# A change to a kernel

A Trainium2 kernel in raw Bass. Each change is traced through the code before it is run; then its result is given, and at the end why.

## The inputs

From the reference program:

~~~python
D_MODEL = 1024
BATCH = 1
SEQ = 2048
DEPTH = 1
CHUNK = 64
HEAD_DIM = 64
EPS = 1e-6
SWA_Q_HEADS = 8
SWA_KV_HEADS = 2
SWA_GROUP = SWA_Q_HEADS // SWA_KV_HEADS
WINDOW = 128
WINDOW_CHUNKS = WINDOW // CHUNK
SB_HEADS = 8
SB_BLOCK = 128
NUM_BUCKETS = 32
MAX_DISTANCE = 128
N_GROUPS = 4
EXPERTS_PER_GROUP = 8
N_EXPERTS = N_GROUPS * EXPERTS_PER_GROUP
TOP_K = 2
D_EXPERT = 512
ROW_BLOCK = 128
A_Q_WIDTH = SWA_Q_HEADS * HEAD_DIM
A_KV_WIDTH = SWA_KV_HEADS * HEAD_DIM
B_WIDTH = SB_HEADS * HEAD_DIM
N_BRANCH = 2
IN_WIDTHS = [A_Q_WIDTH, A_KV_WIDTH, A_KV_WIDTH, B_WIDTH, B_WIDTH, B_WIDTH, N_BRANCH * D_MODEL]
IN_WIDTH = sum(IN_WIDTHS)
IN_SPLITS = [int(v) for v in np.cumsum(IN_WIDTHS)[:-1]]
kernel_name = "hybrid_swa_stickbreak_hmoe_block"
_drawn_inputs = setup_inputs
def setup_inputs(seed: int = 0) -> dict:
    key = jax.random.key(seed)
    ks = jax.random.split(key, 20)
    f32 = jnp.float32
    nrm = lambda k, shape, scale: jax.random.normal(k, shape, f32) * scale
    return {
        "x": nrm(ks[0], (BATCH, SEQ, D_MODEL), 1.0),
        "norm_mix_g": 1.0 + nrm(ks[1], (DEPTH, D_MODEL), 0.02),
        "w_in": nrm(ks[2], (DEPTH, D_MODEL, IN_WIDTH), D_MODEL ** -0.5),
        "b_gate": nrm(ks[3], (DEPTH, N_BRANCH * D_MODEL), 0.02),
        "qa_norm_g": 1.0 + nrm(ks[4], (DEPTH, HEAD_DIM), 0.02),
        "ka_norm_g": 1.0 + nrm(ks[5], (DEPTH, HEAD_DIM), 0.02),
        "sinks": nrm(ks[6], (DEPTH, SWA_Q_HEADS), 0.5),
        "rel_bias_table": nrm(ks[7], (NUM_BUCKETS, SWA_Q_HEADS), 0.1),
        "w_proj_a": nrm(ks[8], (DEPTH, A_Q_WIDTH, D_MODEL), A_Q_WIDTH ** -0.5),
        "w_proj_b": nrm(ks[9], (DEPTH, B_WIDTH, D_MODEL), B_WIDTH ** -0.5),
        "w_out": nrm(ks[10], (DEPTH, D_MODEL, D_MODEL), D_MODEL ** -0.5),
        "norm_ffn_g": 1.0 + nrm(ks[11], (DEPTH, D_MODEL), 0.02),
        "w_group": nrm(ks[12], (DEPTH, D_MODEL, N_GROUPS), D_MODEL ** -0.5),
        "b_group": nrm(ks[13], (DEPTH, N_GROUPS), 0.01),
        "w_router": nrm(ks[14], (DEPTH, D_MODEL, N_EXPERTS), D_MODEL ** -0.5),
        "b_router": nrm(ks[15], (DEPTH, N_GROUPS, EXPERTS_PER_GROUP), 0.01),
        "w1": nrm(ks[16], (DEPTH, N_EXPERTS, D_MODEL, D_EXPERT), D_MODEL ** -0.5),
        "w3": nrm(ks[17], (DEPTH, N_EXPERTS, D_MODEL, D_EXPERT), D_MODEL ** -0.5),
        "w2": nrm(ks[18], (DEPTH, N_EXPERTS, D_EXPERT, D_MODEL), D_EXPERT ** -0.5),
    }
def setup_inputs(seed=0):
    import zlib
    import numpy as np
    out = dict(_drawn_inputs(seed))
    spreads = {}
    factors = {'b_gate': 5.142,
     'qa_norm_g': 8.0,
     'ka_norm_g': 7.195,
     'sinks': 8.0,
     'rel_bias_table': 3.117,
     'b_group': 14.067,
     'b_router': 4.218}
    for name, (base, spread) in spreads.items():
        noise = np.random.default_rng([zlib.crc32(name.encode()), seed]).standard_normal(out[name].shape)
        drawn = base * np.exp(spread * noise) if base else spread * noise
        out[name] = __import__('jax').numpy.asarray(drawn.astype(out[name].dtype))
    for name, factor in factors.items():
        out[name] = (out[name] * factor).astype(out[name].dtype)
    return out
~~~

## The kernel

This version passes the check below. Parts that the changes do not touch are left out, as marked.

~~~python
from contextlib import ExitStack
import numpy as np
import concourse.bass as bass
from concourse import mybir
F32 = mybir.dt.float32
F32R = mybir.dt.float32r
BF16 = mybir.dt.bfloat16
I32 = mybir.dt.int32
ACT = mybir.ActivationFunctionType
ALU = mybir.AluOpType
AX = mybir.AxisListType
P = 128
D = 1024
S = 2048
KD = D // P
NT = S // P
TC = 512
NC_ = S // TC
# ... lines 19 to 26 left out
NE = 32
GR = 4
EG = NE // GR
F = 512
KF = F // P
MAXB = 2 * S // P + NE
TRASH = S
OUT_ROWS = S + P
def passes3(nc, out, w_hi, w_lo, x_hi, x_lo, first, last):
    nc.tensor.matmul(out, w_hi, x_hi, start=first, stop=False)
# ... lines 37 to 39 left out
    def __init__(self, eng, sem, base=0):
        self.eng, self.sem, self.base, self.n = eng, sem, base, 0
# ... lines 42 to 45 left out
def norm_and_values(nc, x, g, ident_d, wv_d, hT_hi, hT_lo, vhl, stage, next_tiles, next_in, stored):
    with ExitStack() as c:
        sb = lambda n, s, d=F32: c.enter_context(nc.sbuf_tensor(n, s, d))
        used = []
        def sem(n):
            used.append(c.enter_context(nc.semaphore(n)))
            return used[-1]
# ... lines 53 to 108 left out
        def _(act):
            nc.scalar.preload_act_table(ACT.Sqrt)
            act.wait_ge(eps_set, 1)
            def square(n):
# ... lines 113 to 119 left out
                nc.scalar.activation(rms[:, v:v + 1], ssq[:, v:v + 1], ACT.Sqrt,
                                     scale=1.0 / D, bias=eps[:, :]).then_inc(rms_ready, 1)
# ... lines 122 to 146 left out
        def _(dve):
            def normalise(n):
# ... lines 149 to 156 left out
                nc.vector.scalar_tensor_tensor(h[:, v, :], xt[:, n % NX, :], rstd[:, v:v + 1], g_bc[:, :],
                                               ALU.mult, ALU.mult).then_inc(h_ready, 1)
            def take_lo(n):
                dve.wait_ge(hi_done, n + 1)
                t, cols = n // 4, slice(n % 4 * P, (n % 4 + 1) * P)
                nc.vector.tensor_tensor(hT_lo[t][:, :, cols], pt[:, n % 2, :, :], hT_hi[t][:, :, cols],
                                        ALU.subtract).then_inc(lo_done, 1)
            def split_wv(q):
                dve.wait_ge(wv_rounded, q + 1)
                nc.vector.tensor_tensor(wv_lo[:, 2 * q:2 * q + 2, :], wv[:, q % 2, :, :],
                                        wv_hi[:, 2 * q:2 * q + 2, :], ALU.subtract).then_inc(wv_split, 1)
            def split_v(n):
                dve.wait_ge(v_rounded, n + 1)
                nc.vector.tensor_tensor(vo[:, n % 2, :, 1, :], pv[:, n % 2, :, :], vo[:, n % 2, :, 0, :],
                                        ALU.subtract).then_inc(v_split, 1)
# ... lines 172 to 185 left out
        def _(pe):
# ... lines 187 to 194 left out
            def values(n):
# ... lines 196 to 198 left out
                t, rows = n // 4, slice(n % 4 * P, (n % 4 + 1) * P)
# ... lines 200 to 211 left out
def projection_and_banded_attention(nc, w_tiles, hT_hi, hT_lo, projF, qk_hi, qk_lo, hT_d, table, onehot, bias_z,
# ... lines 213 to 225 left out
    with ExitStack() as c:
        sb = lambda n, s, d=F32: c.enter_context(nc.sbuf_tensor(n, s, d))
        used = []
        def sem(n):
            used.append(c.enter_context(nc.semaphore(n)))
            return used[-1]
# ... lines 232 to 257 left out
        mx, negm, sneg = sb("ba_mx", [P, 8]), sb("ba_negm", [P, 8]), sb("ba_sneg", [P, 8])
# ... lines 259 to 289 left out
        def _(sp):
# ... lines 291 to 293 left out
            def store_unit(m):
                t, cols = tile_of(m), slice(m % NC_ * TC, (m % NC_ + 1) * TC)
                if m < FIRST:
                    sp.wait_ge(out_hi, m + 1)
                    sp.dma_start(projF[t, :, cols], o_hi[:, m % 2, :].bitcast(F32)).then_inc(stored[m % 2], 16)
                else:
                    sp.wait_ge(out_lo, m - FIRST + 1)
                    sp.dma_start(qk_hi[t - NF, :, cols], o_hi[:, m % 2, :].bitcast(F32)).then_inc(stored[m % 2], 16)
                    sp.dma_start(qk_lo[t - NF, :, cols], o_lo[:, m % 2, :].bitcast(F32)).then_inc(stored[m % 2], 16)
# ... lines 303 to 312 left out
            for h2 in range(2):
                half = slice(h2 * CHUNK, (h2 + 1) * CHUNK)
# ... lines 315 to 334 left out
        def _(pool):
            for half in range(2):
                pool.dma_start(tab[half * NB:(half + 1) * NB, :], table).then_inc(tab_in, 16)
# ... lines 338 to 343 left out
            pool.dma_start(bias_z.rearrange("h (i r) -> h i r", r=ZP),
                           line[:, :].unsqueeze(1).to_broadcast([8, CHUNK, ZP])).then_inc(line_stored, 16)
# ... lines 346 to 348 left out
            for h2 in range(2):
                half = slice(h2 * CHUNK, (h2 + 1) * CHUNK)
# ... lines 351 to 380 left out
        def _(act):
# ... lines 382 to 400 left out
            def rstd(n):
                act.wait_ge(ssq_done, n + 1)
                nc.scalar.activation(lnq[:, :, :], ps_q[:, :, :], ACT.Ln, scale=1.0 / HD,
                                     bias=eps[:, :]).then_inc(act_step, 1)
                nc.scalar.activation(lnk[:, :], ps_k, ACT.Ln, scale=1.0 / HD, bias=eps[:, :]).then_inc(act_step, 1)
# ... lines 406 to 408 left out
                nc.scalar.activation(rq[:, :, :], lnq[:, :, :], ACT.Exp, scale=-0.5).then_inc(act_step, 1)
                nc.scalar.activation(rk[:, :], lnk[:, :], ACT.Exp, scale=-0.5).then_inc(r_ready, 1)
# ... lines 411 to 462 left out
        def _(dve):
            chain = Chain(dve, dve_step)
            def tab_steps():
# ... lines 466 to 469 left out
                nc.vector.tensor_tensor(pair[NB:, :], tab[NB:, :], tab_hi[NB:, :], ALU.subtract).then_inc(tab_split, 1)
# ... lines 471 to 473 left out
            def split_w(t):
                dve.wait_ge(w_rounded, t + 1)
                nc.vector.tensor_tensor(wl[:, t % 2, :, :], w[:, t % 2, :, :], wh[:, t % 2, :, :],
                                        ALU.subtract).then_inc(w_split, 1)
            def take_low(m):
                if m >= FIRST:
                    dve.wait_ge(out_hi, m + 1)
                    nc.vector.tensor_tensor(o_lo[:, m % 2, :], ps[:, m % 2, :], o_hi[:, m % 2, :],
                                            ALU.subtract).then_inc(out_lo, 1)
                if m % NC_ == 1 and m >= NC_ and tile_of(m) + 1 < NTL:
                    split_w(tile_of(m) + 1)
            def norms(n):
# ... lines 486 to 489 left out
                for cc in range(2):
                    own = slice(cc * CHUNK, (cc + 1) * CHUNK)
                    nc.vector.scalar_tensor_tensor(qn[:, cc, :, :], q[:, u, :, own], gq[:, :],
                                                   rq[:, :, own], ALU.mult, ALU.mult)
                nc.vector.scalar_tensor_tensor(kn[:, :], k[:, u, :], gk[:, :], rk[:, :],
                                               ALU.mult, ALU.mult).then_inc(qk_ready, 1)
            def take_scores(n):
                dve.wait_ge(scored, n + 1)
                for g in range(2):
                    for cc in range(2):
                        b = bias_end if n == N - 1 and cc else bias
                        ins = nc.vector.scalar_tensor_tensor(
                            s[:, n % 2, cc, 2 * g:2 * g + 2, :], ps_s[:, g, cc, :, :], HD ** -0.5,
                            b[:, 2 * g:2 * g + 2, :], ALU.mult, ALU.add)
                ins.then_inc(s_ready, 1)
            def maxima(n):
                dve.wait_ge(s_ready, n + 1)
                sinks_all = sink[:, :, :].rearrange("p c t -> p (c t)")
                chain(nc.vector.tensor_reduce(mx[:, :], s[:, n % 2, :, :, :].rearrange("p c t s -> p (c t) s"),
                                              AX.X, ALU.max))
                chain(nc.vector.tensor_tensor(mx[:, :], mx[:, :], sinks_all, ALU.max))
                chain(nc.vector.tensor_scalar(negm[:, :], mx[:, :], -1.0, None, ALU.mult))
                nc.vector.tensor_tensor(sneg[:, :], negm[:, :], sinks_all, ALU.add).then_inc(max_ready, 1)
            def probs(n):
                dve.wait_ge(exp_done, n + 1)
                chain(nc.vector.tensor_tensor(den[:, :], rowsum[:, :], esink[:, :], ALU.add))
                chain(nc.vector.reciprocal(rden[:, :], den[:, :]))
                nc.vector.tensor_tensor(e[:, :, :], e[:, :, :],
                                        rden[:, :].unsqueeze(2).to_broadcast([P, 8, P]), ALU.mult) \
# ... lines 519 to 526 left out
            nc.vector.tensor_tensor(wl[:, 0, 0:KD // 2, :], w[:, 0, 0:KD // 2, :], wh[:, 0, 0:KD // 2, :],
                                    ALU.subtract).then_inc(first_split, 1)
            dve.wait_ge(w_rounded, 1)
            nc.vector.tensor_tensor(wl[:, 0, KD // 2:KD, :], w[:, 0, KD // 2:KD, :], wh[:, 0, KD // 2:KD, :],
                                    ALU.subtract).then_inc(w_split, 1)
# ... lines 532 to 563 left out
        def _(pe):
# ... lines 565 to 601 left out
            def scores(n):
# ... lines 603 to 605 left out
                for cc in range(2):
                    for pr in range(2):
                        for g in range(2):
                            rows = slice(g * HD, (g + 1) * HD)
# ... lines 610 to 659 left out
def stick_breaking_and_gates(nc, qk_hi, qk_lo, vhl, h0_hi, h0_lo, hT_d, w, w_in, wg_tiles, wg_d, b_gate, ident_d, neg_ident, mask_d,
# ... lines 661 to 665 left out
    OFF = [P * r if ch == g else 0 for _, g, ch, r in UNITS]
# ... lines 667 to 701 left out
    with ExitStack() as c:
        sb = lambda n, s, d=F32: c.enter_context(nc.sbuf_tensor(n, s, d))
        sem = lambda n: c.enter_context(nc.semaphore(n))
# ... lines 705 to 720 left out
        ps_y = c.enter_context(nc.psum_tensor("sb_psy", [P, TC], F32))
        ps_g = c.enter_context(nc.psum_tensor("sb_psg", [P, 2, TC], F32))
# ... lines 723 to 743 left out
        def _(sp):
            def load_head(h, cols=slice(0, S), parts=range(6)):
                u, t = h % 2, h // 2
                half = slice(u * HD, (u + 1) * HD)
                done = first_in if cols.stop == TC else head_in[u]
                whole = ((qs, 0, qk_hi, t), (qs, HD, qk_lo, t), (kh, 0, qk_hi, t + 4), (kh, HD, qk_hi, t + 4),
                         (kl, 0, qk_lo, t + 4), (kl, HD, qk_lo, t + 4))
                for i in parts:
                    dst, rows, src, tile = whole[i]
                    sp.dma_start(dst[rows:rows + HD, u, cols].bitcast(F32), src[tile, half, cols]).then_inc(done, 16)
# ... lines 754 to 785 left out
            load_head(0, slice(0, TC))
            sp.dma_start(bias[:, :], b_gate).then_inc(bias_in, 16)
            load_head(0, slice(TC, S))
# ... lines 789 to 830 left out
        def _(act):
            def sigmoids(j):
# ... lines 833 to 835 left out
                nc.scalar.activation(sig[:, j % 5, 0:width], z[:, j % 3, 0:width], ACT.Sigmoid, scale=HD ** -0.5)
                nc.scalar.activation(z[:, j % 3, 0:width], z[:, j % 3, 0:width], ACT.Sigmoid, scale=-HD ** -0.5) \
# ... lines 838 to 849 left out
            def take_gate(it):
# ... lines 851 to 856 left out
                nc.scalar.activation(go[:, it % 2, :], ps_g[:, it % 2, :], ACT.Sigmoid,
                                     bias=bias[:, n:n + 1]).then_inc(g_read, 1)
            def round_w(n, pc):
                part = slice(pc * KD // 2, (pc + 1) * KD // 2)
# ... lines 861 to 864 left out
                nc.scalar.copy(w_hi[:, n % 2, part, :], w[:, n % 2, part, :]).then_inc(w_rounded, 1)
            def take_y2(n):
# ... lines 867 to 869 left out
                nc.scalar.copy(y2[:, :], ps_y[HD:P, :]).then_inc(y2_done, 1)
# ... lines 871 to 890 left out
        def _(dve):
            def scan(j):
                _, g, ch, r = UNITS[j]
                width, first = TC - OFF[j], ch % 2 * TC + OFF[j]
# ... lines 895 to 902 left out
                nc.vector.tensor_tensor_scan(R[:, r, first + 1:first + width + 1], z[:, j % 3, 0:width],
                                             zeros[:, 0:width], start, ALU.mult, ALU.max).then_inc(scan_done, 1)
            def take_lo(j):
                q, r = divmod(j, 4)
                b0 = OFF[j] // P
                part = (slice(None), q % 2, slice(b0, 4), slice(r * P, (r + 1) * P))
                unit(dve, hi_done, j)
                nc.vector.tensor_tensor(aT_lo[part], ps_t[:, j % 2, b0 * P:TC].rearrange("p (b s) -> p b s", s=P),
                                        aT_hi[part], ALU.subtract).then_inc(lo_done, 1)
            def take_y(n):
# ... lines 913 to 915 left out
                nc.vector.tensor_tensor(y[:, n % 2, :], ps_y[0:HD, :], y2[:, :], ALU.add).then_inc(y_read, 1)
            def split_w(n, pc):
                part = slice(pc * KD // 2, (pc + 1) * KD // 2)
                dve.wait_ge(w_rounded, 2 * n + pc + 1)
                nc.vector.tensor_tensor(w_lo[:, n % 2, part, :], w[:, n % 2, part, :], w_hi[:, n % 2, part, :],
                                        ALU.subtract).then_inc(w_split, 1)
# ... lines 922 to 944 left out
        def _(pool):
# ... lines 946 to 952 left out
            for j in range(NU):
                _, g, ch, r = UNITS[j]
                width, first = TC - OFF[j], ch % 2 * TC + OFF[j]
                unit(pool, scan_done, j)
                nc.gpsimd.tensor_tensor(sig[:, j % 5, 0:width], sig[:, j % 5, 0:width],
                                        R[:, r, first:first + width], ALU.mult).then_inc(a_done, 1)
        @block.tensor
        def _(pe):
            def scores(j):
# ... lines 962 to 970 left out
                cols = slice(ch * TC + OFF[j], (ch + 1) * TC)
                t = 4 * g + r
                q_t = qs[:, u, P * t:P * (t + 1)]
                nc.tensor.matmul(z[:, j % 3, 0:width], q_t, kh[:, u, cols], start=True, stop=False)
                if ch == g:
                    nc.tensor.matmul(z[:, j % 3, 0:P], nident[:, :], mask[:, :], start=False, stop=False)
                nc.tensor.matmul(z[:, j % 3, 0:width], q_t, kl[:, u, cols], start=False, stop=True) \
# ... lines 978 to 985 left out
            def product(q):
# ... lines 987 to 995 left out
                for b in range(3, -1, -1):
                    cols = slice(0, (b + 1) * P if ch == g else TC)
                    for part in (aT_hi, aT_lo):
                        last = nc.tensor.matmul(ps_y[:, cols], v[:, u, 4 * ch + b, :], part[:, q % 2, b, cols],
                                                start=ch == g and b == 3 and part is aT_hi,
                                                stop=ch == NC_ - 1 and b == 0 and part is aT_lo)
                last.then_inc(quad_done, 1)
            def gate_group(m):
# ... lines 1004 to 1015 left out
                last = passes3(nc, ps_g[:, it % 2, :], w_hi[:, it % 2, k, :], w_lo[:, it % 2, k, :],
# ... lines 1017 to 1030 left out
def merge_and_output_projection(nc, yaT, ybT, gates, wp_tiles, wo_d, x, g2, wr_d, ident_d, h2_d, out, logits, cst_d, cst, b_all, b_bc,
# ... lines 1032 to 1034 left out
    NO = D // P
    NR = GR + NE
# ... lines 1037 to 1040 left out
    READ = [2 + n * 5 // 4 for n in range(NO + 1)]
    def piece(wp, wo, i):
        return wp[:, i, :, :].rearrange("p k c -> p (k c)") if i < NO else wo[:, i - NO, :]
    with ExitStack() as c:
        sb = lambda n, s, d=F32: c.enter_context(nc.sbuf_tensor(n, s, d))
        sem = lambda n: c.enter_context(nc.semaphore(n))
# ... lines 1047 to 1080 left out
        def _(sp):
# ... lines 1082 to 1128 left out
            sp.dma_start(cst[:, :], cst_d).then_inc(routing_in, 16)
# ... lines 1130 to 1137 left out
        def _(pool):
            nc.gpsimd.memset(eps[:, :], EPS).then_inc(prep, 1)
            pool.wait_ge(w_split, NW - 2)
            for n in range(NT):
                here = slice(n * P, (n + 1) * P)
# ... lines 1143 to 1155 left out
        def _(act):
# ... lines 1157 to 1175 left out
            def norm(n):
# ... lines 1177 to 1182 left out
                nc.scalar.activation(rms[:, :], ssq[:, :], ACT.Sqrt, scale=1.0 / D, bias=eps[:, :]).then_inc(rms_ready, 1)
            def take_h2T(n, hf):
# ... lines 1185 to 1187 left out
                part = slice(hf * KD // 2, (hf + 1) * KD // 2)
                nc.scalar.copy(h2T[:, part, :], ps_t[:, part, :]).then_inc(h2T_ready, 1)
# ... lines 1190 to 1217 left out
        def _(dve):
            def split_w(i):
                dve.wait_ge(w_rounded, i + 1)
                nc.vector.tensor_tensor(piece(wp_lo, wo_lo, i), rows[i % NS], piece(wp_hi, wo_hi, i),
                                        ALU.subtract).then_inc(w_split, 1)
            def split_y(ch, br):
                dve.wait_ge(y_rounded, 2 * ch + br + 1)
                src = y_first if (ch, br) == (0, 1) else y[:, :, :]
                nc.vector.tensor_tensor(y_lo[:, br, :, :], src, y_hi[:, br, :, :], ALU.subtract).then_inc(y_split, 1)
            def weigh(u):
# ... lines 1228 to 1230 left out
                nc.vector.tensor_tensor(ga[:, v, :, :], ps_m[:, u % 3, :, :], ga[:, v, :, :], ALU.mult).then_inc(weighted, 1)
                dve.wait_ge(weighted, u + 1)
                nc.vector.tensor_tensor(ga[:, v, 0, :], ga[:, v, 0, :], ga[:, v, 1, :], ALU.add).then_inc(m_ready, 1)
            def split_m(u):
                ch, n = divmod(u, NO)
                dve.wait_ge(m_rounded, u + 1)
                nc.vector.tensor_tensor(m_lo[:, ch % 2, n, :], ga[:, u % NGS, 0, :], m_hi[:, ch % 2, n, :],
                                        ALU.subtract).then_inc(m_split, 1)
            def norm(n):
                dve.wait_ge(mm_done, n + 1)
                dve.wait_ge(x_in, (n + 1) * 16)
                nc.vector.tensor_tensor(x1, ps[:, :], x1, ALU.add).then_inc(x1_done, 1)
# ... lines 1243 to 1245 left out
                nc.vector.scalar_tensor_tensor(h2, x1, rstd[:, :], g_bc[:, :], ALU.mult, ALU.mult).then_inc(h2_ready, 1)
            def take_logits(n):
# ... lines 1248 to 1250 left out
                nc.vector.tensor_tensor(logits[:, n, :], ps_l[:, 0:NR], b_bc[:, :], ALU.add).then_inc(l_read, 1)
# ... lines 1252 to 1265 left out
            for ch in range(NCH):
# ... lines 1267 to 1269 left out
                for v in range(2):
                    n = 2 * ch + v
                    norm(n)
                    if ch + 1 < NCH:
                        first = (ch + 1) * NO + 4 * v
                        for u in range(first, first + 4):
                            weigh(u)
                            if u > first:
                                split_m(u - 1)
                            if u == first + 1 and n:
                                take_logits(n - 1)
                        split_m(first + 3)
# ... lines 1282 to 1285 left out
        def _(pe):
# ... lines 1287 to 1299 left out
            def half(n, hf):
                ch, part = n // 2, slice(n % 2 * P, (n % 2 + 1) * P)
                cols = slice(hf * TC, (hf + 1) * TC)
                if hf == 0 and n:
                    pe.wait_ge(x1_done, n)
                for k in range(KD):
# ... lines 1306 to 1309 left out
                    last = passes3(nc, ps[:, cols], m_hi[:, ch % 2, k, part], m_lo[:, ch % 2, k, part],
                                   wo_hi[:, k, cols], wo_lo[:, k, cols], k == 0, k == KD - 1)
# ... lines 1312 to 1349 left out
C_IOTA, C_REV4, C_REV8, C_THR, C_TOK, C_TRI, C_ONES, C_TRASH, C_TRASH1 = 0, 128, 132, 140, 156, 172, 300, 428, 429
CW = 430
NPC = KD + KF
BT = MAXB + 3
def routing_and_experts(nc, logits, cst, h2_d, w_pieces, ident_d, out, stage):
    with ExitStack() as c:
        sb = lambda n, s, d=F32: c.enter_context(nc.sbuf_tensor(n, s, d))
        sem = lambda n: c.enter_context(nc.semaphore(n))
        HF, HK, QP = F // 2, KF // 2, KD // 2
        NR, NA, GA = GR + NE, 2 * NT, 8
        idx_all, w_all = sb("idx_all", [P, BT], I32), sb("w_all", [P, MAXB + 1])
        blk_tab, ident = sb("blk_tab", [1, 2 * NE], I32), sb("ex_ident", [P, P])
        wr = sb("ex_w", [P, NPC, D])
        wu_hi, wu_lo = sb("ex_wu_hi", [P, KD, D], F32R), sb("ex_wu_lo", [P, KD, D], F32R)
        wd_hi, wd_lo = sb("ex_wd_hi", [P, 2, KF, D], F32R), sb("ex_wd_lo", [P, 2, KF, D], F32R)
        xg, y = (stage[:, v, :, :].rearrange("p k c -> p (k c)") for v in range(2))
# ... lines 1366 to 1368 left out
        w_rows = sb("ex_w_rows", [P, 1])
        ix_x, ix_y = sb("ex_ix_x", [P, 1], I32), sb("ex_ix_y", [P, 1], I32)
        O = sb("rt_O", [P, NT, NE], BF16)
        tri, ones = sb("rt_tri", [P, P], BF16), sb("rt_ones", [P, P], BF16)
        w, vals = sb("rt_w", [P, 2, NT]), sb("rt_vals", [P, 2, NT, 3], F32R)
        tg = lambda ap, t=NT: ap.rearrange("p (t e) -> p t e", t=t)
        OH = [y[:, k * NT * NE:(k + 1) * NT * NE].rearrange("p (t g e) -> p t g e", t=NT, g=GR) for k in range(2)]
        wide, sel = s[:, :, :].rearrange("p a c -> p (a c)"), g[:, :, :].rearrange("p a c -> p (a c)")
        es, es2, key8, oh0 = (tg(sel[:, i * P:(i + 1) * P]) for i in range(4))
# ... lines 1378 to 1404 stand in the diff
        x_in, x_turned, x_rounded, x_split = (sem("ex_x_" + n) for n in ("in", "turned", "rounded", "split"))
        ix_x_ready, ix_y_ready = sem("ex_ix_x_ready"), sem("ex_ix_y_ready")
        pool_order = sem("ex_pool_order")
        s_ready, g_ready = sem("ex_s_ready"), sem("ex_g_ready")
        g_turned, g_rounded, g_split = sem("ex_g_turned"), sem("ex_g_rounded"), sem("ex_g_split")
        y_clear, y_read = sem("ex_y_clear"), sem("ex_y_read")
        added, y_free = sem("ex_added"), sem("ex_y_free")
        block = c.enter_context(nc.Block())
        iota = cst[:, C_IOTA:C_IOTA + P]
        bc = lambda ap, shape: ap.to_broadcast(shape)
        def bounds(eng, e):
            first = eng.value_load(blk_tab[0:1, bass.ds(e, 1)], min_val=0, max_val=MAXB - 1)
            end = eng.value_load(blk_tab[0:1, bass.ds(e + NE, 1)], min_val=1, max_val=MAXB)
            return first, end
        def all_experts(eng, up_weights, rows):
            def one(e, u, more=True):
                first, end = bounds(eng, e)
                with eng.Fori(first, end) as b:
                    rows(b, first, e, u, more)
                if more:
                    up_weights(e + 1, end)
            with eng.Fori(0, NE // 2 - 1) as i:
                for u in range(2):
                    one(i * 2 + u, u)
            one(NE - 2, 0)
            one(NE - 1, 1, more=False)
        def total(eng):
            return eng.value_load(blk_tab[0:1, 2 * NE - 1:2 * NE], min_val=NE, max_val=MAXB)
        @block.sync
        def _(sp):
# ... lines 1435 to 1438 left out
                sp.dma_start(wr[:, j, :], w_pieces[bass.ds(e * NPC + j, 1), :, :]
                             .rearrange("a p c -> p (a c)")).then_inc(w_in[j], 16)
            def up(e):
                for j in range(KD):
                    sp.wait_ge(up_split, e * KD + (j + 1))
                    load(e + 1, j)
            for j in range(KD):
                sp.wait_ge(up_split, j + 1)
                sp.dma_start(wr[:, j, :], w_pieces[NPC + j, :, :]).then_inc(w_in[j], 16)
# ... lines 1448 to 1454 stand in the diff
                for k in range(KF):
                    load(e + 2, KD + k)
                up(e + 1)
        @block.gpsimd
        def _(pool):
            nc.gpsimd.sem_inc(y_free, 1)
            def fetch(b):
                nc.gpsimd.tensor_copy(ix_x[:, :], idx_all[:, bass.ds(b + 1, 1)]).then_inc(ix_x_ready, 1)
                pool.wait_ge(ix_x_ready, b + 1)
                nc.gpsimd.sem_inc(pool_order, 1)
                nc.gpsimd.indirect_dma_start(xg[:, :], None, h2_d,
                                             bass.IndirectOffsetOnAxis(ap=ix_x[:, 0:1], axis=0)) \
                    .then_inc(x_in, 16)
            def add(b):
                nc.gpsimd.tensor_copy(ix_y[:, :], idx_all[:, bass.ds(b, 1)]).then_inc(ix_y_ready, 1)
                nc.gpsimd.tensor_copy(w_rows[:, :], w_all[:, bass.ds(b, 1)]).then_inc(ix_y_ready, 1)
                pool.wait_ge(ix_y_ready, b * 2 + 2)
                pool.wait_ge(y_read, b + 1)
# ... lines 1473 to 1479 stand in the diff
            fetch(1)
            n = total(pool)
            with pool.Fori(0, n) as b:
                add(b)
                pool.wait_ge(x_turned, b + 2)
                fetch(b + 2)
                pool.wait_ge(added, b * 16 + 16)
                nc.gpsimd.sem_inc(y_free, 1)
            add(n)
            pool.wait_ge(added, n * 16 + 16)
            pool.wait_ge(x_in, n * 16 + 32)
        @block.scalar
        def _(act):
# ... lines 1493 to 1498 stand in the diff
            def first_down(k):
                act.wait_ge(w_in[KD + k], 16)
                nc.scalar.copy(wd_hi[:, 0, k, :], wr[:, KD + k, :]).then_inc(down_rounded, 1)
            act.wait_ge(exp_in, 1)
            nc.scalar.activation(gs, gs, ACT.Exp).then_inc(exp_out, 1)
            first_up(0)
            first_up(1)
            act.wait_ge(exp_in, 2)
            nc.scalar.activation(ed, ed, ACT.Exp).then_inc(exp_out, 1)
            nc.scalar.preload_act_table(ACT.Silu)
            for j in range(2, KD):
                first_up(j)
# ... lines 1511 to 1515 left out
            def up_weights(e, first):
                for j in range(KD):
                    act.wait_ge(w_in[j], e * 16 + 16)
                    act.wait_ge(up_used, first * KD + (j + 1))
                    nc.scalar.copy(wu_hi[:, j, :], wr[:, j, :]).then_inc(up_rounded, 1)
            def down_weights(e, u, b=None, lo=0, hi=KF):
                for k in range(lo, hi):
# ... lines 1523 to 1525 left out
                    nc.scalar.copy(wd_hi[:, u, k, :], wr[:, KD + k, :]).then_inc(down_rounded, 1)
            def rows(b, first, e, u, more):
# ... lines 1528 to 1530 left out
                def round_g(h):
                    act.wait_ge(g_turned, b * 2 + (h + 1))
                    nc.scalar.copy(g_hi[:, h * HK:(h + 1) * HK, :].rearrange("p k r -> p (k r)"),
                                   ps_g[:, h, 0:HF]).then_inc(g_rounded, 1)
# ... lines 1535 to 1540 left out
                    down_weights(e + 1, 1 - u, b, 2, 3)
                silu(1)
                round_x(b + 1)
                round_g(1)
                if more:
                    down_weights(e + 1, 1 - u, b, 3, 4)
            def take_y(b):
                act.wait_ge(block_done, b + 1)
                act.wait_ge(ix_y_ready, b * 2 + 2)
                act.wait_ge(y_free, b + 1)
# ... lines 1551 to 1562 stand in the diff
            E = logits[:, :, GR:NR].rearrange("p t (g e) -> p t g e", g=GR)
            by_group = wide.rearrange("p (t g e) -> p t g e", t=NT, g=GR)
            by_expert = wide.rearrange("p (t e) -> p t e", t=NT)
            def first_max(out1h, src, m, key, kmax, rev, width):
                ch(V.tensor_reduce(m, src, AX.X, ALU.max))
                ch(V.tensor_tensor(key, src, bc(m.unsqueeze(2), [P, NT, width]), ALU.is_equal))
                ch(V.tensor_tensor(key, key, bc(rev.unsqueeze(1), [P, NT, width]), ALU.mult))
                ch(V.tensor_reduce(kmax, key, AX.X, ALU.max))
                ch(V.tensor_tensor(out1h, key, bc(kmax.unsqueeze(2), [P, NT, width]), ALU.is_equal))
            first_max(ohg, G, gm, key4, gk, cst[:, C_REV4:C_REV4 + GR], GR)
            V.tensor_tensor(gs, G, bc(gm.unsqueeze(2), [P, NT, GR]), ALU.subtract).then_inc(exp_in, 1)
            ch(V.tensor_tensor(by_group, E, bc(ohg.unsqueeze(3), [P, NT, GR, EG]), ALU.mult))
            ch(V.tensor_reduce(es, by_group.rearrange("p t g e -> p t e g"), AX.X, ALU.add))
            rev8 = cst[:, C_REV8:C_REV8 + EG]
            first_max(oh[0], es, mx0, key8, gk, rev8, EG)
            ch(V.scalar_tensor_tensor(es2, oh[0], -3.0e38, es, ALU.mult, ALU.add))
            first_max(oh[1], es2, mx1, key8, gk, rev8, EG)
            V.tensor_tensor(ed, mx1, mx0, ALU.subtract).then_inc(exp_in, 1)
            for k in range(2):
                ch(V.tensor_tensor(OH[k], bc(ohg.unsqueeze(3), [P, NT, GR, EG]),
                                   bc(oh[k].unsqueeze(2), [P, NT, GR, EG]), ALU.mult))
            flat = [OH[k].rearrange("p t g e -> p t (g e)") for k in range(2)]
            V.tensor_tensor(O[:, :, :], flat[0], flat[1], ALU.add).then_inc(O_ready, 1)
            trash, trash1 = cst[:, C_TRASH:C_TRASH + 1], cst[:, C_TRASH1:C_TRASH1 + 1]
            dve.wait_ge(exp_out, 2)
            ch(V.tensor_reduce(gsum, gs, AX.X, ALU.add))
            ch(V.reciprocal(gtop, gsum))
# ... lines 1590 to 1602 stand in the diff
                ch(V.tensor_tensor(by_expert, dest, flat[k], ALU.mult))
                ch(V.tensor_reduce(d[:, k * NT:(k + 1) * NT], by_expert, AX.X, ALU.add))
            ch(V.tensor_copy(di, d))
# ... lines 1606 to 1642 stand in the diff
            def up_weights(e, first):
                for j in range(KD):
                    dve.wait_ge(up_rounded, e * KD + (j + 1))
                    nc.vector.tensor_tensor(wu_lo[:, j, :], wr[:, j, :], wu_hi[:, j, :],
                                            ALU.subtract).then_inc(up_split, 1)
            def down_piece(n, u, k):
                dve.wait_ge(down_rounded, n * KF + (k + 1))
                nc.vector.tensor_tensor(wd_lo[:, u, k, :], wr[:, KD + k, :], wd_hi[:, u, k, :],
                                        ALU.subtract).then_inc(down_split, 1)
            def first_up(j):
                dve.wait_ge(up_rounded, j + 1)
                nc.vector.tensor_tensor(wu_lo[:, j, :], wr[:, j, :], wu_hi[:, j, :], ALU.subtract).then_inc(up_split, 1)
            def rows(b, first, e, u, more):
                def gate(h):
                    dve.wait_ge(s_ready, b * 2 + (h + 1))
                    nc.vector.tensor_tensor(g[:, h, :], ps_h[:, h, 1, :], s[:, h, :], ALU.mult).then_inc(g_ready, 1)
                def split_g(h):
                    dve.wait_ge(g_rounded, b * 2 + (h + 1))
                    part = slice(h * HK, (h + 1) * HK)
                    nc.vector.tensor_tensor(g_lo[:, part, :].rearrange("p k r -> p (k r)"), ps_g[:, h, 0:HF],
                                            g_hi[:, part, :].rearrange("p k r -> p (k r)"),
                                            ALU.subtract).then_inc(g_split, 1)
                gate(0)
                if more:
                    down_piece(b + 1, 1 - u, 0)
                    down_piece(b + 1, 1 - u, 1)
                split_g(0)
                if more:
                    down_piece(b + 1, 1 - u, 2)
                gate(1)
                split_x(b + 1)
                split_g(1)
# ... lines 1675 to 1687 stand in the diff
            nc.tensor.sem_inc(up_used, KD)
            nc.tensor.sem_inc(block_done, 1)
            pe.wait_ge(sums_ready, 1)
            pe.wait_ge(O_ready, 1)
            for t in range(NT):
                last = nc.tensor.matmul(ps_c[:, 0:NE], ones[:, :], O[:, t, :], start=t == 0, stop=t == NT - 1)
            last.then_inc(counted, 1)
            nc.tensor.matmul(ps_r, tri[:, :], O[:, :, :], start=True, stop=False)
            for t in range(NT - 1):
                last = nc.tensor.matmul(ps_r[:, t + 1:, :], ones[:, :],
                                        O[:, t, :].unsqueeze(1).to_broadcast([P, NT - 1 - t, NE]),
# ... lines 1699 to 1708 stand in the diff
            pe.wait_ge(ident_in, 16)
            def turn_x(b):
                pe.wait_ge(x_in, b * 16 + 16)
                for k in range(KD):
                    last = nc.tensor.transpose(ps_x[:, k, :], xg[:, k * P:(k + 1) * P], ident[:, :])
                last.then_inc(x_turned, 1)
            def rows(b, first, e, u, more):
                def up(h, lo, hi):
                    for q in range(lo, hi):
                        j = h * QP + q
                        pe.wait_ge(up_split, e * KD + (j + 1))
                        for k in (2 * q, 2 * q + 1):
                            cols = slice((k % 2) * F, (k % 2 + 1) * F)
                            last = passes3(nc, ps_h[:, h, :, :].rearrange("p a c -> p (a c)"), x_hi[:, k, :],
                                           x_lo[:, k, :], wu_hi[:, j, cols], wu_lo[:, j, cols], k == 0, k == KD - 1)
                        last.then_inc(up_used, 1)
                def turn_g(h):
                    pe.wait_ge(g_ready, b * 2 + (h + 1))
                    for k in range(HK):
                        last = nc.tensor.transpose(ps_g[:, h, k * P:(k + 1) * P], g[:, h, k * P:(k + 1) * P], ident[:, :])
                    last.then_inc(g_turned, 1)
                def down(k):
                    pe.wait_ge(down_split, first * KF + (k + 1))
                    for m in range(2):
                        cols = slice(m * TC, (m + 1) * TC)
                        last = passes3(nc, ps_y[:, cols], g_hi[:, k, :], g_lo[:, k, :], wd_hi[:, u, k, cols],
                                       wd_lo[:, u, k, cols], k == 0, k == KF - 1)
# ... lines 1736 to 1739 left out
                up(1, 0, QP // 2)
                turn_g(0)
                up(1, QP // 2, QP)
                turn_x(b + 1)
                turn_g(1)
                pe.wait_ge(g_split, b * 2 + 1)
                pe.wait_ge(y_read, b + 1)
                down(0)
                down(1)
# ... lines 1749 to 1756 stand in the diff
    with ExitStack() as c:
        dram = lambda n, s: nc.dram_tensor(n, s, F32, kind="Internal").ap()
        projF = dram("projF", [NF, P, SPAD])
        qk_hi, qk_lo = dram("qk_hi", [NQK, P, S]), dram("qk_lo", [NQK, P, S])
        gates = dram("gates", [NG, P, S])
        wg_d = dram("wg_d", [2, NG, P, KD, P])
        hT_d, vhl = dram("hT_d", [2, NC_, P, KD, TC]), dram("vhl", [HB, P, NT, P])
        bias_z = dram("band_bias", [8, CHUNK * (CHUNK + P)])
        yaT, ybT = dram("yaT", [4, P, S]), dram("ybT", [4, P, S])
        h2 = dram("h2", [OUT_ROWS, D])
        stage = c.enter_context(nc.sbuf_tensor("w_stage", [P, 2, KD, P], F32))
# ... lines 1768 to 1771 left out
        with ExitStack() as c0:
            chunk = lambda n, where: where.enter_context(nc.sbuf_tensor(n, [P, KD, TC], F32R))
            h0_hi, h0_lo = chunk("h0_hi", c0), chunk("h0_lo", c0)
            with ExitStack() as c1:
# ... lines 1776 to 1778 left out
                ip_sems = projection_and_banded_attention(nc, w_in, hT_hi, hT_lo, projF, qk_hi, qk_lo, hT_d, table, onehot,
# ... lines 1780 to 1783 left out
        sb = lambda n, s, d: c.enter_context(nc.sbuf_tensor(n, s, d))
        logits, cst, b_bc = sb("logits", [P, NT, GR + NE], F32), sb("rt_cst", [P, CW], F32), sb("rt_bias", [P, GR + NE], F32)
        merge_and_output_projection(nc, yaT, ybT, gates, wp, wo, x, g2, wr, ident, h2, out, logits, cst_d, cst, b_all, b_bc,
                                    stage, mo_w_in, yb_stored, gates_stored)
        routing_and_experts(nc, logits, cst, h2, w_exp, ident, out, stage)
def constants():
    f = np.float32
    p = np.arange(P)
    cst = np.zeros((P, CW), f)
    cst[:, C_IOTA:C_IOTA + P] = p
    cst[:, C_REV4:C_REV4 + GR] = np.arange(GR, 0, -1)
    cst[:, C_REV8:C_REV8 + EG] = np.arange(EG, 0, -1)
    cst[:, C_THR:C_THR + NT] = P * np.arange(NT)
    cst[:, C_THR] = -1
    cst[:, C_TOK:C_TOK + NT] = p[:, None] + P * np.arange(NT) + 1
    cst[:, C_TRI:C_TRI + P] = p[:, None] < p[None, :]
    cst[:, C_ONES:C_ONES + P] = 1
    cst[:, C_TRASH] = TRASH + p
    cst[:, C_TRASH1] = TRASH + p + 1
# ... lines 1803 to 1807 left out
    return {
# ... lines 1809 to 1813 left out
        "cst_d": cst,
    }
def kernel(**inputs):
# ... lines 1817 to 1829 left out
    w13 = np.stack([a["w1"][0], a["w3"][0]], axis=2).reshape(NE, KD // 2, 2, P, 2, 2, F // 2) \
        .transpose(0, 5, 1, 3, 2, 4, 6).reshape(NE, KD, P, 2 * F)
    w_exp = np.concatenate([w13, a["w2"][0].reshape(NE, KF, P, D)], axis=1).reshape(NE * (KD + KF), P, D)
    arrays = {
# ... lines 1834 to 1842 left out
        "table": a["rel_bias_table"],
# ... lines 1844 to 1859 left out
~~~

## The check

Each version is built for the chip and then run in the instruction-level simulator with its race detector on. The run must end, and the outputs must be finite and agree with the reference within bounds. A version can fail by a data race, a semaphore race, a deadlock, NaN or inf, wrong values, a read of memory that it has not written, or a refusal by the build. The simulator fills memory that was never written with NaN and refuses most reads of bytes that still belong to an earlier tile.

## Change 1, to the kernel above

~~~diff
--- before.py
+++ after.py
@@ -1378,27 +1378,29 @@
         d, hi, lo = (sel[:, i * NA:(i + 1) * NA] for i in range(3))
         di, hi_i, lo_i = (sel[:, i * NA:(i + 1) * NA].bitcast(I32) for i in range(3, 6))
         nblk, ends, off = (sel[:, i * NE:(i + 1) * NE] for i in range(6, 9))
-        blk1h = xg[:, 0:GA * 64].rearrange("p (a b) -> p a b", a=GA)
-        small = xg[:, GA * 64:]
+        blk1h = y[:, 0:GA * 64].rearrange("p (a b) -> p a b", a=GA)
+        small = xg[:, 0:512]
         oh = [oh0, tg(small[:, 0:P])]
         key4, ohg, gs = (tg(small[:, P + i * 64:P + (i + 1) * 64]) for i in range(3))
         gm, gk, gsum, gtop, mx0, mx1, ed, sd = (small[:, 320 + i * NT:320 + (i + 1) * NT] for i in range(8))
-        mx, tmp = [mx0, mx1], small[:, 448:512]
+        mx, tmp = [mx0, mx1], wide[:, 0:64]
+        first = sb("rt_first", [P, NA, 2], F32R)
         dest = logits[:, :, 0:NE]
-        row1h = wd_hi[:, 1, 0:2, :].rearrange("p k c -> p (k c)").rearrange("p (v a r) -> p v a r", v=2, a=GA)
+        row1h = wd_hi[:, 1, :, :].rearrange("p k c -> p (k c)").rearrange("p (a r) -> p a r", a=NA)
         rows1h = wd_lo[:, 1, 0:3, :].rearrange("p k c -> p (k c)").rearrange("p (v a c b) -> p v a c b", v=2, a=GA, c=3)
         ps_h = c.enter_context(nc.psum_tensor("ex_ps_h", [P, 2, 2, HF], F32))
         ps_x = c.enter_context(nc.psum_tensor("ex_ps_x", [P, KD, P], F32))
         ps_g = c.enter_context(nc.psum_tensor("ex_ps_g", [P, 2, TC], F32))
         ps_y = c.enter_context(nc.psum_tensor("ex_ps_y", [P, D], F32))
         ps_r, ps_c = ps_h[:, 0, :, :].rearrange("p a c -> p (a c)").rearrange("p (t e) -> p t e", t=NT), ps_h[:, 1, 0, :]
-        ps_b = ps_g[:, 0, :]
+        ps_b, ps_f = ps_g[:, 0, :], ps_g[:, 1, 0:2]
         w_in = [sem(f"ex_w_in{j}") for j in range(NPC)]
         step, ident_in = sem("rt_step"), sem("rt_ident_in")
         exp_in, exp_out, sums_ready = sem("rt_exp_in"), sem("rt_exp_out"), sem("rt_sums_ready")
         O_ready, counted, ranked = sem("rt_O_ready"), sem("rt_counted"), sem("rt_ranked")
         hot_ready, hot_used = sem("rt_hot_ready"), sem("rt_hot_used")
-        idx_ready, tab_ready = sem("rt_idx_ready"), sem("rt_tab_ready")
+        first_hot, first_used, first_ready = sem("rt_first_hot"), sem("rt_first_used"), sem("rt_first_ready")
+        blk_ready, tab_ready = sem("rt_blk_ready"), sem("rt_tab_ready")
         up_rounded, up_split, up_used = sem("ex_up_rounded"), sem("ex_up_split"), sem("ex_up_used")
         down_rounded, down_split = sem("ex_down_rounded"), sem("ex_down_split")
         block_done = sem("ex_block_done")
@@ -1448,7 +1450,7 @@
             for k in range(KF):
                 sp.wait_ge(down_split, k + 1)
                 sp.dma_start(wr[:, KD + k, :], w_pieces[NPC + KD + k, :, :]).then_inc(w_in[KD + k], 16)
-            sp.wait_ge(tab_ready, 1)
+            sp.wait_ge(blk_ready, 1)
             with sp.Fori(0, NE - 2) as e:
                 end = sp.value_load(blk_tab[0:1, bass.ds(e + NE, 1)], min_val=1, max_val=MAXB)
                 sp.wait_ge(down_split, end * KF + KF)
@@ -1473,7 +1475,7 @@
                 nc.gpsimd.sem_inc(pool_order, 1)
                 nc.gpsimd.indirect_dma_start(out, bass.IndirectOffsetOnAxis(ap=ix_y[:, 0:1], axis=0),
                                              y[:, :], None, compute_op=ALU.add).then_inc(added, 16)
-            pool.wait_ge(idx_ready, 1)
+            pool.wait_ge(first_ready, 1)
             fetch(0)
             pool.wait_ge(tab_ready, 1)
             pool.wait_ge(x_turned, 1)
@@ -1493,6 +1495,8 @@
             nc.scalar.preload_act_table(ACT.Exp)
             nc.scalar.copy(tri[:, :], cst[:, C_TRI:C_TRI + P])
             nc.scalar.copy(ones[:, :], cst[:, C_ONES:C_ONES + P]).then_inc(sums_ready, 1)
+            nc.scalar.activation(ps_y[:, :].rearrange("p (a b) -> p a b", a=KD), bc(iota.unsqueeze(1), [P, KD, P]),
+                                 ACT.Copy, scale=0.0).then_inc(y_clear, 1)
             def first_up(j):
                 act.wait_ge(w_in[j], 16)
                 nc.scalar.copy(wu_hi[:, j, :], wr[:, j, :]).then_inc(up_rounded, 1)
@@ -1551,12 +1555,11 @@
                 nc.scalar.activation(y[:, :], ps_y[:, :], ACT.Copy, scale=w_rows[:, :]).then_inc(y_read, 1)
             round_x(0)
             act.wait_ge(y_clear, 1)
-            act.wait_ge(tab_ready, 1)
+            act.wait_ge(blk_ready, 1)
             all_experts(act, up_weights, rows)
             take_y(total(act))
         @block.vector
         def _(dve):
-            nc.vector.memset(ps_y[:, :], 0.0).then_inc(y_clear, 1)
             V = nc.vector
             ch = Chain(dve, step)
             G = logits[:, :, 0:GR]
@@ -1590,13 +1593,20 @@
             ch(V.tensor_scalar(sd, ed, 1.0, None, ALU.add))
             ch(V.reciprocal(sd, sd))
             dve.wait_ge(counted, 1)
-            blocks = wide.rearrange("p (e t) -> p e t", e=NE)
-            ch(V.tensor_tensor(blocks, bc(ps_c[:, 0:NE].unsqueeze(2), [P, NE, NT]),
-                               bc(cst[:, C_THR:C_THR + NT].unsqueeze(1), [P, NE, NT]), ALU.is_gt))
-            ch(V.tensor_reduce(nblk, blocks, AX.X, ALU.add))
+            ch(V.tensor_scalar(nblk, ps_c[:, 0:NE], float(P - 1), None, ALU.add))
+            ch(V.tensor_copy(di, nblk))
+            ch(V.tensor_single_scalar(di, di, 7, ALU.logical_shift_right))
+            ch(V.tensor_copy(nblk, di))
+            ch(V.tensor_scalar(nblk, nblk, 1.0, None, ALU.max))
             ch(V.tensor_tensor_scan(ends, cst[:, C_ONES:C_ONES + NE], nblk, 0.0, ALU.mult, ALU.add))
             ch(V.tensor_tensor(off, ends, nblk, ALU.subtract))
+            V.tensor_copy(blk_tab[:, NE:2 * NE], ends[0:1, :])
+            ch(V.tensor_copy(blk_tab[:, 0:NE], off[0:1, :]))
             ch(V.tensor_scalar(off, off, float(P), None, ALU.mult))
+            ch(V.tensor_tensor(w[:, 0, :], gtop, sd, ALU.mult))
+            for k in range(2):
+                V.tensor_copy(vals[:, k, :, 0], cst[:, C_TOK:C_TOK + NT])
+            ch(V.tensor_tensor(w[:, 1, :], w[:, 0, :], ed, ALU.mult))
             dve.wait_ge(ranked, 1)
             ch(V.tensor_tensor(dest, ps_r, bc(off.unsqueeze(1), [P, NT, NE]), ALU.add))
             for k in range(2):
@@ -1606,37 +1616,41 @@
             V.tensor_single_scalar(hi_i, di, 7, ALU.logical_shift_right)
             ch(V.tensor_single_scalar(lo_i, di, P - 1, ALU.bitwise_and))
             V.tensor_copy(hi, hi_i)
-            V.tensor_copy(lo, lo_i)
-            ch(V.tensor_tensor(w[:, 0, :], gtop, sd, ALU.mult))
-            ch(V.tensor_tensor(w[:, 1, :], w[:, 0, :], ed, ALU.mult))
-            for k in range(2):
-                V.tensor_copy(vals[:, k, :, 0], cst[:, C_TOK:C_TOK + NT])
+            ch(V.tensor_copy(lo, lo_i))
+            V.scalar_tensor_tensor(first[:, :, :], bc(hi.unsqueeze(2), [P, NA, 2]), 0.0,
+                                   bc(vals[:, :, :, :].rearrange("p k t c -> p (k t) c")[:, :, 0:1], [P, NA, 2]),
+                                   ALU.is_equal, ALU.mult)
+            for m in range(NA // GA):
+                part = slice(m * GA, (m + 1) * GA)
+                V.tensor_tensor(row1h[:, part, :], bc(iota.unsqueeze(1), [P, GA, P]),
+                                bc(lo[:, part].unsqueeze(2), [P, GA, P]), ALU.is_equal).then_inc(first_hot, 1)
+            for cols in (slice(0, 1), slice(MAXB + 1, BT)):
+                V.tensor_scalar(idx_all[:, cols], iota[:, cols], 0.0, trash, ALU.mult, ALU.add)
+            V.memset(w_all[:, 0:1], 0.0).then_inc(blk_ready, 1)
             ch(V.tensor_copy(vals[:, :, :, 1], w[:, :, :]))
             ch(V.tensor_tensor(vals[:, :, :, 2], w[:, :, :], vals[:, :, :, 1], ALU.subtract))
+            dve.wait_ge(first_used, 1)
+            ch(V.tensor_scalar(tmp[:, 0:1], ps_f[:, 0:1], 0.0, trash1, ALU.is_equal, ALU.mult))
+            V.scalar_tensor_tensor(idx_all[:, 1:2], ps_f[:, 0:1], -1.0, tmp[:, 0:1], ALU.add, ALU.add) \
+                .then_inc(first_ready, 1)
             val = vals[:, :, :, :].rearrange("p k t c -> p (k t) c")
             for m in range(NA // GA):
                 v, part = m % 2, slice(m * GA, (m + 1) * GA)
-                if m >= 2:
-                    dve.wait_ge(hot_used, m - 1)
-                V.tensor_tensor(row1h[:, v, :, :], bc(iota.unsqueeze(1), [P, GA, P]),
-                                bc(lo[:, part].unsqueeze(2), [P, GA, P]), ALU.is_equal)
                 if m:
                     dve.wait_ge(hot_ready, m)
                 ch(V.tensor_tensor(blk1h, bc(iota[:, 0:64].unsqueeze(1), [P, GA, 64]),
                                    bc(hi[:, part].unsqueeze(2), [P, GA, 64]), ALU.is_equal))
+                if m >= 2:
+                    dve.wait_ge(hot_used, m - 1)
                 V.tensor_tensor(rows1h[:, v, :, :, :], bc(blk1h.unsqueeze(2), [P, GA, 3, 64]),
                                 bc(val[:, part, :].unsqueeze(3), [P, GA, 3, 64]), ALU.mult).then_inc(hot_ready, 1)
-            V.tensor_tensor(blk_tab[:, 0:NE], ends[0:1, :], nblk[0:1, :], ALU.subtract)
-            ch(V.tensor_copy(blk_tab[:, NE:2 * NE], ends[0:1, :]))
-            for cols in (slice(0, 1), slice(MAXB + 1, BT)):
-                V.tensor_scalar(idx_all[:, cols], iota[:, cols], 0.0, trash, ALU.mult, ALU.add)
-            ch(V.memset(w_all[:, 0:1], 0.0))
-            dve.wait_ge(hot_used, NA // GA)
-            ch(V.tensor_scalar(tmp, ps_b[:, 0:64], 0.0, trash1, ALU.is_equal, ALU.mult))
-            V.scalar_tensor_tensor(idx_all[:, 1:MAXB + 1], ps_b[:, 0:64], -1.0, tmp, ALU.add, ALU.add) \
-                .then_inc(idx_ready, 1)
-            ch(V.tensor_copy(w_all[:, 1:MAXB + 1], ps_b[:, 64:128]))
-            V.tensor_tensor(w_all[:, 1:MAXB + 1], w_all[:, 1:MAXB + 1], ps_b[:, 128:192], ALU.add).then_inc(tab_ready, 1)
+            def table():
+                dve.wait_ge(hot_used, NA // GA)
+                ch(V.tensor_scalar(tmp[:, 1:], ps_b[:, 1:64], 0.0, trash1, ALU.is_equal, ALU.mult))
+                V.scalar_tensor_tensor(idx_all[:, 2:MAXB + 1], ps_b[:, 1:64], -1.0, tmp[:, 1:], ALU.add, ALU.add)
+                ch(V.tensor_copy(w_all[:, 1:MAXB + 1], ps_b[:, 64:128]))
+                V.tensor_tensor(w_all[:, 1:MAXB + 1], w_all[:, 1:MAXB + 1], ps_b[:, 128:192], ALU.add) \
+                    .then_inc(tab_ready, 1)
             def split_x(b):
                 dve.wait_ge(x_rounded, b + 1)
                 nc.vector.tensor_tensor(x_lo[:, :, :], ps_x[:, :, :], x_hi[:, :, :], ALU.subtract).then_inc(x_split, 1)
@@ -1675,13 +1689,13 @@
                 if more:
                     down_piece(b + 1, 1 - u, 3)
             first_up(0)
-            first_up(1)
             split_x(0)
-            for j in range(2, KD):
+            table()
+            for j in range(1, KD):
                 first_up(j)
             for k in range(KF):
                 down_piece(0, 0, k)
-            dve.wait_ge(tab_ready, 1)
+            dve.wait_ge(blk_ready, 1)
             all_experts(dve, up_weights, rows)
         @block.tensor
         def _(pe):
@@ -1699,10 +1713,15 @@
                                         start=False, stop=t == NT - 2)
             last.then_inc(ranked, 1)
             for m in range(NA // GA):
+                pe.wait_ge(first_hot, m + 1)
+                for a in range(m * GA, (m + 1) * GA):
+                    last = nc.tensor.matmul(ps_f, row1h[:, a, :], first[:, a, :], start=a == 0, stop=a == NA - 1)
+            last.then_inc(first_used, 1)
+            def table(m):
                 pe.wait_ge(hot_ready, m + 1)
                 for i in range(GA):
                     a = m * GA + i
-                    last = nc.tensor.matmul(ps_b[:, 0:192], row1h[:, m % 2, i, :],
+                    last = nc.tensor.matmul(ps_b[:, 0:192], row1h[:, a, :],
                                             rows1h[:, m % 2, i, :, :].rearrange("p c b -> p (c b)"),
                                             start=a == 0, stop=a == NA - 1)
                 last.then_inc(hot_used, 1)
@@ -1749,8 +1768,11 @@
                 pe.wait_ge(g_split, b * 2 + 2)
                 down(2)
                 down(3)
+            for m in range(NA // GA - 1):
+                table(m)
             turn_x(0)
-            pe.wait_ge(tab_ready, 1)
+            table(NA // GA - 1)
+            pe.wait_ge(blk_ready, 1)
             all_experts(pe, lambda e, first: None, rows)
 def build(nc, x, g1, w_in, w_vb, w_gate, b_gate, g_q, g_k, sinks, table, wp, wo, g2, wr, b_all, w_exp,
           ident, pair_ones, neg_ident, mask, onehot, cst_d, out):
~~~

### Trace

1. The hunks in order.
   - Aliases: `blk1h` moves to `y[:, 0:512]`, `small` to `xg[:, 0:512]`, `tmp` to `wide[:, 0:64]`. `first` is new. `row1h` takes all of `wd_hi[:, 1]`. `ps_f` is `ps_g[:, 1, 0:2]`. `first_hot`, `first_used`, `first_ready` and `blk_ready` are new, and `idx_ready` goes.
   - SP waits `blk_ready` where it waited `tab_ready`.
   - Pool's `fetch(0)` waits `first_ready`.
   - ACT clears `ps_y` in place of DVE, and waits `blk_ready` before its expert loop.
   - DVE: block counts by shift, `blk_tab` early, a block-0 index column, and `table()` deferred until after `split_x(0)`.
   - PE: block-0 matmuls, `table(m)` split around `turn_x(0)`, and a `blk_ready` wait.

2. Shapes. `row1h` needs NA·P = 32·128 = 4096 columns, and `wd_hi[:, 1, :, :]` has 4·1024 = 4096. `rows1h` needs 2·8·3·64 = 3072 of `wd_lo` slot 1, unchanged. `small` ends at 320 + 8·16 = 448, inside 512. `blk1h` is 8·64 = 512. All fit.

3. Space: `first` adds 32·2·4 = 256 bytes per partition. Visible or inferable tiles are `wr` 49152, `wu` 65536, `wd` 65536 and `stage` 8192, making 188416. Lines 1366 to 1368 are left out. If they hold `x_hi/x_lo` (8192), `s/g` (4096) and `g_hi/g_lo` (4096), the sum is 204800. Then `idx_all` 268, `w_all` 260, `blk_tab` 256, `ident` 512, three scalars 12, `O` 1024, `tri/ones` 512, `w` 128 and `vals` 384 give 208156. `logits` 2304, `cst` 1720 and `b_bc` 144 give 212324, and `first` makes 212580. The Trainium skill's SBUF page puts the usable part at about 208 KiB, 212992. It fits with a thin margin, subject to the unseen lines.

4. Are the counts the same? Previously the thresholds were −1, 128, …, 1920, so the result was max(1, ceil(c/128)). Now (c+127)>>7, then max with 1: c=0 gives 0 then 1; c=128 gives 255>>7=1; c=129 gives 2; c=2048 gives 16. Equal. `di` is 32 int columns (sel 96:128) and `nblk` is 192:224, disjoint, each step under `ch`. The old `es` under `di` has been consumed.

5. `blk_tab`: `V.tensor_copy(blk_tab[:, NE:2 * NE], ends[0:1, :])` and the `off` copy precede `off`'s scaling, with `ch` between. The stored starts are therefore unscaled block numbers. `V.memset(w_all[:, 0:1], 0.0).then_inc(blk_ready, 1)` comes many chained steps later, so SP, ACT and PE read finished bytes.

6. Block 0's index. `first` holds token+1 where hi==0. `vals[..., 0]` was written before the chained `w[:, 1, :]`; `ch(V.tensor_copy(lo, lo_i))` follows `hi`. PE sums `row1h[:, a]` against `first[:, a]` for a=0..31, start at a=0 and stop at 31, giving token+1 at row r or 0. The index column becomes token, or 0−1+trash1 = trash. Both output columns are equal and only one is read. `first` precedes the `first_hot` increments on DVE, and PE waits 1, 2, 3, 4. The operands are legal: one PSUM tensor and one SBUF tensor in the last DVE op.

7. Does `fetch(0)` overwrite live `small`? `first_ready` follows every use: `gtop`, `sd` and `ed` are last read in the `w` lines, `oh[1]` in `OH`, and `gs`/`ed` by ACT before `exp_out` 2, which DVE awaits. `table()` uses `tmp` in `wide` and `trash1` in `cst`. Nothing reads `small` afterwards. Pool reads column 1 while DVE later writes columns 2..64, disjoint; column 0 and 65.. were already written.

8. Now that ACT waits only `blk_ready`, can it write `s` over `tmp`? A silu on half 0 needs PE's up products j=0..3, which wait `up_split` to 4. DVE issues `first_up(1)` only after `table()`, whose `ch` on the `w_all` copy follows the last `tmp` read. Ordered through PE.

9. Can ACT write `wd_hi[:, 1]` over `row1h`? Lines 1523 to 1525 are left out, but the data for expert 1's down piece is loaded by SP after `sp.wait_ge(down_split, k + 1)`, and `down_piece(0, 0, k)` follows `table()`, which waited `hot_used` 4. PE's up products also follow `table(3)` on PE. The last `row1h` read thus comes before the new weights exist. `wd_lo` slot 1 is written by DVE itself, later.

10. Can `take_y(0)` write `y` over `blk1h`? `block_done` is 1 at once, and `y_free` is 1. However, `act.wait_ge(ix_y_ready, b * 2 + 2)` needs Pool's `add(0)`, which comes after `pool.wait_ge(tab_ready, 1)`. `tab_ready` follows all `blk1h` use. `OH` in `y` is read out by the `by_expert` multiplies before `blk1h` starts. Closed.

11. `ps_y` clear: iota·0 over [P, 8, 128] fills 1024 fp32 values, two banks. iota is finite and `cst` was already read just above for `tri`. Any other engine there? PE's `down(0)` waits `y_read` 1, which follows ACT's own read; DVE no longer touches it. A 4-byte ScalarE write to PSUM is allowed by the Trainium skill's PSUM page.

12. PSUM banks: `ps_b` is in bank 0 of `ps_g`, `ps_f` in bank 1. DVE reads `ps_f` after `first_used`, while PE may write only `ps_b`. PE's start flag in one bank cannot clear the other, since the PSUM page limits it to the output's bank. `turn_g` comes after `g_ready`, after `table()`.

13. Slots in the loop: m=0,1 fill both halves of `rows1h`; m=2 waits `hot_used` 1, m=3 waits 2. `blk1h` is rewritten after `hot_ready` m. PE runs `table(0..2)` without further input, so m=3 proceeds.

14. Is there a cycle? PE stops at `turn_x(0)` for `x_in`, which needs only `first_ready`, already given before the loop. Then `table(3)` needs `hot_ready` 4, given. DVE's `split_x(0)` needs ACT's `round_x(0)`, after `first_up`/`first_down`, whose initial weights do not depend on DVE's later steps. DVE's `table()` then needs PE's `table(3)`, which follows `turn_x(0)` and not `x_split`. Pool waits `tab_ready`, then `x_turned`. No ring forms. Semaphore counts are single-producer throughout.

15. Weighing: the riskiest access is the reuse of `s`, `y` and `wd_hi` slot 1 now that ACT no longer waits `tab_ready`. `up_split` after `table()`, `ix_y_ready` after `tab_ready` and `down_split` after `table()` close these. Remaining doubt is the thin space margin and unseen lines. The forecast is a pass.

Verdict before the run: it passes the check (chance of passing: 86 in 100).

### Result

The version passed the check. It also gave the right result on a Trainium2 chip.

## Why change 1 passed

A near version failed with a data race:

~~~text
RaceCondition: Single-core race (core 0)
WRITE(ex_g) without proper synchronization with prior op READ(ex_g) which is DVE instruction #1460, but this WRITE is only synchronized with DVE instructions through #1459.
Prior Instruction I-21020 : DVE TensorCopy wait:S[rt_step]>=31 out=[dt.int32@blk_tab_set:[[64, 1], [1, 32]]] in=[dt.float32@ex_g_set+256:[[512, 1], [1, 32]]] 
[cut]
~~~

From that version to this one:

~~~diff
--- before.py
+++ after.py
@@ -1601,6 +1601,6 @@
             ch(V.tensor_tensor_scan(ends, cst[:, C_ONES:C_ONES + NE], nblk, 0.0, ALU.mult, ALU.add))
             ch(V.tensor_tensor(off, ends, nblk, ALU.subtract))
-            V.tensor_copy(blk_tab[:, 0:NE], off[0:1, :])
             V.tensor_copy(blk_tab[:, NE:2 * NE], ends[0:1, :])
+            ch(V.tensor_copy(blk_tab[:, 0:NE], off[0:1, :]))
             ch(V.tensor_scalar(off, off, float(P), None, ALU.mult))
             ch(V.tensor_tensor(w[:, 0, :], gtop, sd, ALU.mult))
~~~

The change fills `blk_tab` early and then rescales `off` in place with `ch(V.tensor_scalar(off, off, float(P), None, ALU.mult))`. That is where it could most easily break: the copy of the unscaled starts must finish reading `off` before it is rewritten. The line that keeps it right is `ch(V.tensor_copy(blk_tab[:, 0:NE], off[0:1, :]))`, since the chained step after it waits for it.

In the near version both `blk_tab` copies were plain `V.` calls. The message names the prior reader: a DVE TensorCopy from `ex_g_set+256` into the first 32 elements of `blk_tab`. `off` is `sel[:, 8 * NE:9 * NE]`, columns 256 to 287 of `g`, so this is the `off` copy, #1460. The writer is cut from the message and is likely the in-place scaling, synchronised only through #1459.

The rule comes from the message: DVE program order alone does not satisfy the checker for this write after read. The unchained `ends` copy now stands before the chained one, and no printed line rewrites `ends` nearby. The body of `Chain` is partly left out. Whether the near version would go wrong on a chip was not run.

The trace in hindsight. Step 5 decided the risk that the near version exposes: "precede `off`'s scaling, with `ch` between" is exactly what that version lacked. Step 15 ranked the reuse of `s`, `y` and `wd_hi` slot 1 as riskiest, and steps 8 to 10 close those with printed waits, except that ACT's own waits before a silu (step 8) and in `down_weights` (step 9) stand in left-out lines.

Recounted: 212580 bytes against about 208 KiB, a thin margin; `hot_used` reaches 4; c=0, 128, 129 and 2048 give 1, 1, 2 and 16 blocks.

Step 3 rested on left-out tiles and step 9 on left-out waits in `down_weights`; step 14 took the first weight loads partly from left-out lines. The pass settles the space doubt and shows no race or deadlock in the simulated run; the chip run gave the right result.

To carry over. When a change adds a copy of part of a tile (here `off[0:1, :]`) just before the whole tile is rewritten in place on the same VectorE queue, check that the copy, or a later instruction that the rewrite waits for, is in the semaphore chain, or that an explicit drain stands between; the checker does not accept program order alone for such a pair.
